# A change to a kernel

A Trainium2 kernel in raw Bass. Each change is traced through the code before it is run; then its result is given, and at the end why.

## The inputs

From the reference program:

~~~python
D_MODEL = 1024
BATCH = 1
SEQ = 256
DEPTH = 2
FOX_HEADS = 8
FOX_HEAD_DIM = 64
MLA_HEADS = 8
MLA_Q_RANK = 256
MLA_KV_RANK = 128
MLA_NOPE_DIM = 64
MLA_ROPE_DIM = 32
MLA_V_DIM = 64
ROPE_THETA = 10000.0
DN_HEADS = 8
DN_HEAD_DIM = 64
DN_CONV_WIDTH = 4
DN_CHUNK = 64
D_FF = 2816
Q_BLOCK = 128
N_BRANCH = 3
NORM_EPS = 1e-6
FOX_WIDTH = FOX_HEADS * FOX_HEAD_DIM
MLA_QK_DIM = MLA_NOPE_DIM + MLA_ROPE_DIM
MLA_WIDTH = MLA_HEADS * MLA_V_DIM
DN_WIDTH = DN_HEADS * DN_HEAD_DIM
IN_WIDTHS = (FOX_WIDTH, FOX_WIDTH, FOX_WIDTH, FOX_HEADS,
             MLA_Q_RANK, MLA_KV_RANK, MLA_ROPE_DIM,
             DN_WIDTH, DN_WIDTH, DN_WIDTH, DN_WIDTH, DN_HEADS, DN_HEADS,
             N_BRANCH * D_MODEL)
N_IN = sum(IN_WIDTHS)
CTX_LEN = 256
GRID_W = 64
HEAD_DIM = 64
AXIS_DIM = HEAD_DIM // 2
ATTN_WIDTH = D_MODEL // 2
N_Q_HEADS = ATTN_WIDTH // HEAD_DIM
N_KV_HEADS = N_Q_HEADS // 4
KV_WIDTH = N_KV_HEADS * HEAD_DIM
FOURIER_WIDTH = D_MODEL // 4
FOURIER_GROUP = 64
def setup_inputs(seed=0):
    out = dict(first_inputs(seed))
    for name, value in second_inputs(seed + 1).items():
        if name != "x":
            out[name + "_2"] = value
    return out
def setup_inputs(seed=0):
    import zlib
    import numpy as np
    out = dict(_drawn_inputs(seed))
    spreads = {}
    factors = {'mla_q_norm': 3.885,
     'ctx_2': 3.888,
     'norm1_g_2': 8.0,
     'norm2_g_2': 4.58,
     'q_norm_g_2': 8.0,
     'k_norm_g_2': 8.0,
     'gmlp_v_g_2': 8.0,
     'b_spatial_2': 8.0}
    for name, (base, spread) in spreads.items():
        noise = np.random.default_rng([zlib.crc32(name.encode()), seed]).standard_normal(out[name].shape)
        drawn = base * np.exp(spread * noise) if base else spread * noise
        out[name] = jnp.asarray(drawn.astype(out[name].dtype))
    for name, factor in factors.items():
        out[name] = (out[name] * factor).astype(out[name].dtype)
    return out
~~~

## The kernel

This version passes the check below. Parts that the changes do not touch are left out, as marked.

~~~python
from contextlib import ExitStack
import numpy as np
import concourse.bass as bass
from concourse import mybir
F32 = mybir.dt.float32
BF16 = mybir.dt.bfloat16
I32 = mybir.dt.int32
ALU = mybir.AluOpType
ACT = mybir.ActivationFunctionType
AX_X = mybir.AxisListType.X
EXP_LN = "natural_log_exp_and_others"
P = 128
T = 256
TT = T // P
D = 1024
KD = D // P
DEPTH = 2
FF = 2816
KF = FF // P
# ... lines 20 to 24 left out
HD = 64
CHUNK = 64
CHUNKS = T // CHUNK
TAPS = 4
EPS = 1e-6
NEG = -1e30
LEVELS = (1, 2, 4, 8, 16, 32)
SLOTS = 3
FULL = 8 * 512
FOX_SCALE = HD ** -0.5
MLA_SCALE = 96 ** -0.5
TURN = 2 * np.pi
TURN_PARTS = (6.28125, 2.0 ** -22 * round((TURN - 6.28125) * 2.0 ** 22))
TURN_PARTS += (TURN - sum(TURN_PARTS),)
ROUND = 1.5 * 2.0 ** 23
HALF_TURN, QUARTER_TURN = 3.1415925, float(np.float32(np.pi / 2))
FFN_UP, FFN_DOWN = GU_GROUPS, 6
FFN_MU = FFN_UP + FFN_DOWN
TWO_UP, TWO_DOWN = 8, 8
TWO_MU = TWO_UP + TWO_DOWN
# ... lines 45 to 50 stand in the diff
FFN_GROUPS = [("gu", FULL, 0)] * FFN_UP + [("down", 2 * n * 512, 0) for _ in range(2) for n in DOWN_HALF]
MIX_GROUPS = ([(n, FULL, 2) for n in ("lat", "fq", "fk", "fv", "dq", "dk", "dv")]
              + [("uqkv", 2 * 1024 + 2 * 512, 8), ("dz", FULL, 2)]
              + [("gate", FULL, 2), ("br", 4 * 512, 2)] * 6 + [("out", FULL, 2)] * 2)
ONE_GROUPS = FFN_GROUPS + MIX_GROUPS + FFN_GROUPS
TWO_GROUPS = ([("q", FULL, 2), ("kuv", FULL, 2), ("fg", FULL, 2)] + [("out", FULL, 2)] * 2
              + [("m1", FULL, 0)] * TWO_UP + [("m2", FULL, 0)] * TWO_DOWN)
TWOA_GROUPS = [("fg", FULL, 3) if g[0] == "fg" else g for g in TWO_GROUPS]
TWOA_GROUPS[4] = ("out", FULL, 3)
SECTIONS = {"load": (1, []), "one": (DEPTH, ONE_GROUPS), "cload": (1, []), "ctx": (1, TWO_GROUPS),
            "twoa": (1, TWOA_GROUPS), "two": (1, TWO_GROUPS)}
ADA_TURN = 12
def places(groups):
    seen, unit, out = {}, 0, {}
    for n, (name, width, units) in enumerate(groups):
        i = seen.get(name, 0)
        seen[name] = i + 1
# ... lines 68 to 70 left out
GROUP = {s: places(g) for s, (_, g) in SECTIONS.items()}
UNITS = {s: sum(g[2] for g in gs) for s, (_, gs) in SECTIONS.items()}
# ... lines 73 to 84 left out
    out, seen, at = {}, {}, 0
# ... lines 86 to 91 left out
FFN_STREAM = ([("gu", FULL)] * GU_GROUPS + [("block", KF * P), ("ada", FULL), ("block", KF * P)] * 4 + [("ada", FULL)])
MIX_STREAM = ([(n, FULL) for n in ("lat", "fq", "fk", "fv", "dq", "dk", "dv")]
              + [("uq", 2 * 1024), ("uk", 512), ("uv", 512), ("dz", FULL)]
              + [("gate", FULL), ("br", 4 * 512)] * 6 + [("out", FULL), ("ada", FULL)] * 2)
TWO_STREAM = ([(n, FULL) for n in ("q", "kuv", "fg")] + [("out", FULL)] * 2 + [("m1", FULL)] * TWO_UP
              + [("block", KF2 * P)] * KD)
STREAM = {"load": ({}, 0), "cload": ({}, 0), "one": stream_places(FFN_STREAM + MIX_STREAM + FFN_STREAM),
          "ctx": stream_places(TWO_STREAM), "kv": stream_places([("kuv", FULL)]),
          "twoa": stream_places(TWO_STREAM), "two": stream_places(TWO_STREAM)}
def one_order():
    def lin(name, *parts):
        return [("lin", (name, i)) for i in parts]
    def one(*names):
        return [(n[:-1].removesuffix("_"), int(n[-1])) for n in names]
# ... lines 106 to 160 left out
def spots(order):
    at, out, uses = 0, {}, [0, 0, 0]
    last = 2
    for step in order:
# ... lines 165 to 167 left out
        for _ in range(n):
# ... lines 169 to 173 left out
SPOT, SPOTS, SPOT_USES = {}, {}, {}
# ... lines 175 to 178 left out
V_FFN1, V_MIX, V_FFN2, V_BGATE, V_QN, V_KVN = 0, 8, 16, 24, 48, 50
# ... lines 180 to 193 left out
class Signal:
    def __init__(self, handle, counts, first=0):
        counts.setdefault("twoa", counts.get("two", 0))
        self.handle, self.counts, self.start, at = handle, counts, {}, first
        for sec, (turns, _) in SECTIONS.items():
            self.start[sec] = at
            at += turns * counts.get(sec, 0)
    def at(self, c, k):
        return self.handle, self.counts.get(c.sec, 0) * c.turn + (self.start[c.sec] + k)
# ... lines 203 to 205 left out
def build(nc, stream, x_in, ctx_in, cond, positions, vec1, vec2, bada, consts, tables, out):
    with ExitStack() as ctx:
        def sb(name, shape, dt=F32):
            return ctx.enter_context(nc.sbuf_tensor(name, shape, dt))
        def sem(name):
            return ctx.enter_context(nc.semaphore(name))
        def signal(name, first=0, **counts):
            return Signal(sem(name), counts, first)
        slot = [sb(f"weights{s}", [P, FULL]) for s in range(SLOTS)]
        xT = sb("residual", [P, KD, T])
# ... lines 216 to 226 left out
        ones = sb("ones", [P, P])
# ... lines 228 to 230 left out
        vqv = sb("fox_values_mla_qk_mla_values", [P, FULL])
# ... lines 232 to 298 left out
        spot = ctx.enter_context(nc.psum_tensor("spots", [P, 6, 512], F32))
# ... lines 300 to 303 left out
        w_bank, v_bank = spot[:, 4, 0:T], spot[:, 5, 0:T]
# ... lines 305 to 309 left out
        loaded = [signal(f"weights_loaded{s}", **{k: 16 * loads_of(SECTIONS[k][1], s) for k in SECTIONS})
# ... lines 311 to 328 left out
        final_made = sem("final_norm_made")
        final_squares, final_sums, final_rstd = sem("final_squares_made"), sem("final_squares_summed"), sem("final_rstd_made")
        keys_loaded = sem("second_key_weights_loaded")
        kv_scaled, kv_normed = sem("second_key_input_scaled"), sem("second_key_input_normed")
# ... lines 333 to 336 left out
        vec_here = signal("vectors_loaded", one=16)
# ... lines 338 to 353 left out
        merged_made = signal("branches_merged", one=4)
        qk_scaled = signal("qk_normed", ctx=1, twoa=2, two=1)
        qk_turned = signal("qk_turned", two=1)
        g_sums = signal("gmlp_sums_made", ctx=1, two=1)
        g_made = signal("gmlp_normed", ctx=1, two=1)
        mix_made = signal("gmlp_done", ctx=1, two=1)
        kept = signal("context_kept", ctx=2)
        given = signal("context_given", two=2)
        tables_here = sem("tables_loaded")
        vec_b_here = signal("second_vectors_loaded", ctx=32, twoa=16, two=0)
        ctx_here = sem("context_loaded")
        ctx_squares = sem("context_squares_made")
        cond_here = sem("condition_loaded")
        bias_here = sem("adaln_bias_loaded")
        cond_made = sem("condition_gate_made")
        consts_here = sem("constants_loaded")
        consts_made = sem("constants_made")
        ones_made = sem("ones_made")
        turn_here = sem("rotary_angles_made")
        turn_done = sem("rotary_tables_made")
        x_here = sem("residual_loaded")
        pos_here = sem("positions_loaded")
        stored = sem("output_stored")
        half_here = sem("first_weight_half_here")
        def unit(c, name, i, part=0):
            if name in UQKV:
                u = GROUP[c.sec]["uqkv", 0][1] + UQKV[name] + part
            else:
                u = GROUP[c.sec][name, i][1] + part
            return u, u % 2
        def taken(c, u):
            return lin_taken[u % 2].at(c, u // 2 + 1)
        def spot_of(c, step, i=0):
            n, s, _ = SPOT[c.sec][step][i]
            return n, spot[:, 2 * s:2 * s + 2, :], s
        def spot_use(c, step, i=0):
            _, s, use = SPOT[c.sec][step][i]
            return spot_taken[s].at(c, use + 1)
        def residual(c):
            return (ctx_res, ctx_rstd) if c.sec == "ctx" else (xT, rstd)
        def main(c):
            return c.sec in ("twoa", "two")
        def key_unit(c, part):
            return unit(c, "out", 1, 2)[0] if part else unit(c, "fg", 0, 2)[0]
# ... lines 398 to 416 left out
                w = w[:, :].rearrange("p (e k h m c) -> p h m e k c", e=2, k=n, h=2, m=2)
                return w[:, 0, :, 0], w[:, 0, :, 1], w[:, 1, :, 0], w[:, 1, :, 1]
            w = w[:, 0:8 * n * P].rearrange("p (h m k e c) -> p h m e k c", h=2, m=2, k=n, e=2)
            return w[:, 0, :, 0], w[:, 0, :, 1], w[:, 1, :, 0], w[:, 1, :, 1]
        def mu_sum(c, k):
            n = mu_half(c, k)
            return w_sum["one" if c.sec == "one" else "two"][k % 2][:, 0:2 * n * P].rearrange("p (m k c) -> p m k c", m=2, k=n)
        def mu_moving(c, which, k):
            if k < mu_up(c):
                return lambda kt: (act[:, kt, :], act[:, 4 + kt, :], kt)
            chunk = (k - mu_up(c)) % (3 if c.sec == "one" else 4)
            return lambda kt: (hT[:, 8 * chunk + 2 * kt, :], hT[:, 8 * chunk + 2 * kt + 1, :], 4 * chunk + kt)
        def mu_bank(c, which, k):
            return lin[:, (k + 1 + which) % 2 if c.sec == "one" else k % 2, 0:T]
        def mu_diffs(c, k):
            return x_diff if k < mu_up(c) else h_diff["one" if c.sec == "one" else "two"]
# ... lines 433 to 439 stand in the diff
                sp.sem_inc(signal_.handle, 1)
            base = 0
            for sec, (turns, groups) in SECTIONS.items():
                keys_at, size = STREAM["kv"]
                keys_at = base + keys_at["kuv", 0]
                base += size if sec == "twoa" else 0
                places_, size = STREAM[sec]
                names = [name for name, _ in GROUP[sec]]
                last = [u + g[2] for (_, u), g in zip(GROUP[sec].values(), groups)]
                def before(c, n):
                    if n < SLOTS:
                        return p3_done.at(c, n - (SLOTS - 1))
                    if groups[n - SLOTS][2]:
                        return lin_ready.at(c, last[n - SLOTS])
                    bases = MU_GROUP[sec]
                    which = len([b for b in bases if b <= n - SLOTS]) - 1
                    return p3_done.at(c, (MUS[sec] // len(bases)) * which + (n - SLOTS - bases[which]) + 1)
                def load_keys():
                    sp.wait_ge(*p3_done.at(Place("ctx"), TWO_UP + 7))
                    src = stream[bass.ds(keys_at, P * FULL)].rearrange("(p k c) -> p k c", p=P, k=KD)
                    sp.dma_start(kv_w[:, :, 0:P], src[:, :, 0:P]).then_inc(keys_loaded, 16)
                    sp.dma_start(kv_w[:, :, P:2 * P], src[:, :, 384:512]).then_inc(keys_loaded, 16)
                def load_small():
                    sp.dma_start(angle[:, 2, :].bitcast(I32), positions.to_broadcast([P, T])).then_inc(pos_here, 16)
                    sp.dma_start(cst[:, :], consts).then_inc(consts_here, 16)
                    sp.dma_start(cond_s, cond).then_inc(cond_here, 16)
                    sp.dma_start(bias_a, bada).then_inc(bias_here, 16)
                def load(n, start, wait):
                    (name, i), w, here = list(GROUP[sec])[n], slot[n % SLOTS], loaded[n % SLOTS]
                    sp.wait_ge(*wait)
                    if name == "down":
                        which, k = i // FFN_DOWN, i % FFN_DOWN
                        half, first = DOWN_HALF[k % 3], 8 * P * (k % 3)
                        pair = P * (2 * KF * P + FULL)
                        dst = w[:, 0:8 * half * P].rearrange("p (a o w) -> p a o w", a=2, o=2)
                        for o in range(2):
                            at = start + places_["block", 8 * which + 4 * (k // 3) + o]
                            rows_ = stream[bass.ds(at, 2 * pair)].rearrange("(a x) -> a x", a=2)[:, 0:P * KF * P]
                            sp.dma_start(dst[:, :, o, :], rows_.rearrange("a (p w) -> p a w", p=P)[
                                :, :, first:first + 2 * half * P]).then_inc(here.handle, 16)
                    elif name == "m2":
                        at, first = start + places_["block", 4 * (i // 4)], 8 * P * (i % 4)
                        rows_ = stream[bass.ds(at, 4 * P * KF2 * P)].rearrange("(a p w) -> p a w", a=4, p=P)
                        sp.dma_start(w[:, :].rearrange("p (a w) -> p a w", a=4), rows_[:, :, first:first + 8 * P]
                                     ).then_inc(here.handle, 16)
                    elif name == "uqkv":
                        at = 0
                        for part_, width in (("uq", 2 * 1024), ("uk", 512), ("uv", 512)):
                            sp.dma_start(w[:, at:at + width], stream[bass.ds(start + places_[part_, 0], P * width)].rearrange(
# ... lines 489 to 498 stand in the diff
                            "(p w) -> p w", p=P)).then_inc(here.handle, 16)
                if turns == 1:
                    for n in range(len(groups)):
                        load(n, base, before(Place(sec), n))
                        if (sec, n) == ("twoa", 1):
                            load_keys()
                else:
                    for l in range(turns):
                        for n in range(len(groups)):
                            load(n, l * size + base, before(Place(sec, l), n))
                            if (sec, l, n) == ("one", 0, 1):
                                load_small()
                base += turns * size
            c = Place("two")
            sp.wait_ge(*x_taken.at(c, TWO_UP + 4))
            sp.dma_start(out[:, 0:4, :], xT[:, 0:4, :]).then_inc(stored, 16)
            sp.wait_ge(*low_made.at(c, 1))
            sp.dma_start(out[:, 6:KD, :], xT[:, 6:KD, :]).then_inc(stored, 16)
            sp.wait_ge(*x_taken.at(c, TWO_MU))
            sp.dma_start(out[:, 4:6, :], xT[:, 4:6, :]).then_inc(stored, 16)
            sp.wait_ge(stored, 48)
        @block.gpsimd
        def _(pool):
# ... lines 522 to 529 left out
            pool.dma_start(vec[:, :], vec1[0]).then_inc(vec_here.handle, 16)
            for l in range(DEPTH - 1):
                pool.wait_ge(*normed.at(Place("one", l), 3 * KD))
                pool.dma_start(vec[:, :], vec1[bass.ds(l + 1, 1)].rearrange("a p v -> (a p) v")
                               ).then_inc(vec_here.handle, 16)
# ... lines 535 to 543 left out
            give(slice(0, 1))
# ... lines 545 to 549 left out
            give(slice(1, 2))
        @block.tensor
        def _(pe):
            def group(c, name, i=0, turns=0):
                n = GROUP[c.sec][name, i][0]
                pe.wait_ge(*loaded[n % SLOTS].at(c, (turns + loads_before(SECTIONS[c.sec][1], n)) * 16))
# ... lines 556 to 559 left out
            def free_spot(c, step, i=0):
                _, banks, s = spot_of(c, step, i)
                _, _, use = SPOT[c.sec][step][i]
# ... lines 563 to 571 left out
            def sum_begun(c):
                banks = free_spot(c, ("sum", 1))
                pe.wait_ge(*res_sums.at(c, 2))
                pe.matmul(banks[:, 0, 0:T], ones[:, :], part[:, :], start=True, stop=False, skip_group_check=True)
            def square_sums(c, i):
                banks = free_spot(c, ("sum", i))
                if (c.sec, i) == ("ctx", 2):
                    pe.wait_ge(final_sums, 1)
                    pe.matmul(banks[:, 0, 0:T], ones[:, :], act[:, 0, :], start=True, stop=False)
                    pe.matmul(banks[:, 0, 0:T], ones[:, :], act[:, 1, :], start=False, stop=True
# ... lines 582 to 593 left out
                if c.sec == "one" or i != 1:
                    mm = pe.matmul(banks[:, 0, 0:T], ones[:, :], ctx_part if context else part[:, :], start=True, stop=not late,
                                   skip_group_check=True)
                for n, kt in enumerate(late):
# ... lines 598 to 607 left out
                    mm = pe.matmul(banks[:, 0, 0:T], ones[:, :], sq[:, kt, :], start=False, stop=(n == len(late) - 1),
                                   skip_group_check=True)
# ... lines 610 to 620 left out
            def multiply(c, which):
# ... lines 622 to 624 left out
                before = (which or c.sec != "one")
                pe.wait_ge(*lin_taken[0].at(c, halves[c.sec] if before else 0))
                if not (c.sec == "one" and which):
                    pe.wait_ge(*lin_taken[1].at(c, halves[c.sec] if before else 0))
                pe.wait_ge(*spot_taken[2].at(c, SPOT_USES[c.sec][2] if before else 0))
                def quarter(dst, weights, n, moving, first):
                    for m in range(2):
                        for kt in range(n):
                            mm = pe.matmul(dst[:, m * P:m * P + P], weights[:, m, kt, :], moving(kt),
                                           start=(first and m == 0 and kt == 0), stop=(kt == n - 1), skip_group_check=True)
                    return mm
                def normed_tile(k, kt, tile):
                    if k == 0:
                        whole = kt >= 4 and c.sec == "one" and c.turn and not which
                        pe.wait_ge(*normed.at(c, norms + (KD if whole else kt + 1)))
                    return tile
                def raw(k):
                    n_group = MU_GROUP[c.sec][which] + k
                    opening = (c.sec, c.turn, n_group) == ("one", 0, 0)
                    if opening:
                        pe.wait_ge(half_here, 16)
                    else:
                        pe.wait_ge(*loaded[n_group % SLOTS].at(c, loads_before(SECTIONS[c.sec][1], n_group) * 16))
                    (a11, a12, _, _), n = mu_quarters(c, which, k), mu_half(c, k)
                    moving = mu_moving(c, which, k)
                    if k >= up:
                        units = DOWN_HALF if c.sec == "one" else (2,) * 4
                        chunk = (k - up) % len(units)
                        pe.wait_ge(*hidden_made.at(c, up * which + sum(units[:chunk + 1])))
                    pe.wait_ge(*x_taken.at(c, base + k - 1))
                    if k == 1 and c.sec == "one" and which:
                        pe.wait_ge(*lin_taken[1].at(c, halves[c.sec]))
# ... lines 657 to 663 stand in the diff
                    if k == 0 and c.sec == "one":
                        square_sums(*input_sum(c, which))
                def middle(k):
                    (a11, _, a21, _), n = mu_quarters(c, which, k), mu_half(c, k)
                    moving, (t1, t2, _) = mu_moving(c, which, k), mu_diffs(c, k)
                    if k == 0:
                        pe.wait_ge(*x_diffs.at(c, 4 * which + 2))
                    pe.wait_ge(*c1_kept.at(c, base + k + 1))
                    pe.wait_ge(*sums_made.at(c, 4 * (base + k) + 3))
                    quarter(mu_bank(c, which, k), a11, n, lambda kt: t2[:, moving(kt)[2], :], False).then_inc(p6_done.handle, 1)
                    if k == 0:
                        pe.wait_ge(*x_diffs.at(c, 4 * which + 4))
                    pe.wait_ge(*c21_made.at(c, base + k))
                    quarter(v_bank, a21, n, lambda kt: moving(kt)[0][:, P:T], True).then_inc(p7_done.handle, 1)
                    pe.wait_ge(*u2_kept.at(c, base + k + 1))
                    quarter(mu_bank(c, which, k), mu_sum(c, k), n, lambda kt: t1[:, moving(kt)[2], :], False
                            ).then_inc(p5_done.handle, 1)
                def end(k):
                    (_, a12, _, a22), n = mu_quarters(c, which, k), mu_half(c, k)
                    moving, (_, _, t4) = mu_moving(c, which, k), mu_diffs(c, k)
# ... lines 684 to 705 left out
            def plain(c, name, i, part):
                u, _ = unit(c, name, i, part)
# ... lines 708 to 710 left out
                if name == "lat":
                    pe.wait_ge(*x_taken.at(c, FFN_MU - 1 + part))
                    for m in range(2):
                        for n, kt in enumerate((0, 1, 2, 3, 6, 7, 4, 5)):
# ... lines 715 to 736 left out
            def dense_part(c, name, i, part, first, end):
# ... lines 738 to 740 left out
                for quarter in range(first, end):
                    m, k0 = quarter // 2, 4 * (quarter % 2)
                    for kt in range(k0, k0 + 4):
                        col = kt * 512 + (2 * part + m) * P
                        mm = pe.matmul(dst[:, m * T:m * T + T], w[:, col:col + P], act[:, kt, :], start=(kt == 0),
                                       stop=(kt == KD - 1), skip_group_check=True)
                if end == 4:
                    mm.then_inc(lin_ready.handle, 1)
            def latnorm(c):
                banks = free_spot(c, ("latnorm", 0))
                pe.wait_ge(*squares.at(c, 1))
                pe.matmul(banks[:, 0, 0:T], ones[:, :], sq[:, 0, :], start=True, stop=False)
                pe.matmul(banks[:, 0, 0:T], ones[:, :], sq[:, 1, :], start=False, stop=True)
                pe.matmul(banks[:, 0, T:2 * T], ones[:, :], sq[:, 2, :], start=True, stop=True
                          ).then_inc(spot_ready.handle, 1)
            def rows(c):
                banks = free_spot(c, ("rowcols", 0))
                pe.wait_ge(*rows_done.at(c, 1))
                for t in range(TT):
                    tok = slice(t * P, t * P + P)
# ... lines 761 to 770 left out
            def scores(c, i):
# ... lines 772 to 786 left out
                for (t, e), dst in zip(tiles, parts):
                    rows_, keys = slice(HD * e, HD * e + HD), (P, T)[t]
                    pe.matmul(dst, qk[rows_, p, t * P:t * P + P], qk[rows_, 4 + p, 0:keys], start=(t == 0), stop=False,
                              skip_group_check=True)
                for e in range(2):
                    diagonal = banks[:, e, :].rearrange("p (t c) -> p t c", t=2)[:, :, 0:P]
                    pe.matmul(diagonal, identb[:, :], causal[:, :].unsqueeze(1).to_broadcast([P, 2, P]), start=False,
                              stop=False, skip_group_check=True)
                for (t, e), dst in zip(tiles, parts):
                    keys = (P, T)[t]
                    if fox:
                        mm = pe.matmul(dst, head_row(2 * p + e).to_broadcast([ROWS, P]),
                                       row[ROWA:ROWA + ROWS, 1, 0:keys], start=False, stop=True, skip_group_check=True)
                    else:
                        mm = pe.matmul(dst, qr[HD * e:HD * e + 32, p, t * P:t * P + P], kr[HD * e:HD * e + 32, 0:keys],
                                       start=False, stop=True, skip_group_check=True)
# ... lines 803 to 811 left out
            def values(c, i):
# ... lines 813 to 819 left out
                for at, keys, b in ((0, 0, 0), (P, 0, 1), (P, 1, 2)):
                    for e in range(2):
                        col = (2 * p + e) * HD
                        mm = pe.matmul(banks[HD * e:HD * e + HD, 0, at:at + P], vn[:, keys, col:col + HD],
                                       probT[:, i % 2, e, b * P:b * P + P], start=(keys == 0), stop=(b != 1),
                                       skip_group_check=True)
# ... lines 826 to 863 left out
            def decay_heads(c, t):
                _, banks, _ = spot_of(c, ("pairs", t))
                return [banks[:, e, :].rearrange("p (q c) -> p q c", q=PAIRS) for e in range(2)], slice(t * P, t * P + P)
            def pairs(c, t):
                free_spot(c, ("pairs", t))
                heads, tok = decay_heads(c, t)
                for e in range(2):
                    pe.matmul(heads[e], identb[:, :], delta_mask[:, :].unsqueeze(1).to_broadcast([P, PAIRS, P]),
                              start=True, stop=False, skip_group_check=True)
                for e in range(2):
                    first = ROWA + H + e
                    ones_ = cst[ROWA:ROWA + ROWS, first:first + H - e:2].unsqueeze(2).to_broadcast([ROWS, PAIRS, P])
                    pe.matmul(heads[e], row[ROWA:ROWA + ROWS, 1, tok], ones_, start=False, stop=False,
                              skip_group_check=True)
            def decay(c, t):
                heads, tok = decay_heads(c, t)
                for e in range(2):
                    for q in range(PAIRS):
                        mm = pe.matmul(heads[e][:, q, :], head_row(H + 2 * q + e).to_broadcast([ROWS, P]),
                                       row[ROWA:ROWA + ROWS, 2, tok], start=False, stop=True, skip_group_check=True)
                mm.then_inc(spot_ready.handle, 1)
            def pairwise(c, name, rhs, t):
# ... lines 886 to 888 left out
                tok = slice(t * P, t * P + P)
                for p in range(PAIRS):
                    for e in range(2):
                        half = slice(HD * e, HD * e + HD)
                        mm = pe.matmul(banks[:, e, p * P:p * P + P], qkv[half, 4 + p, tok], rhs[half, p, tok],
                                       start=True, stop=True)
                mm.then_inc(spot_ready.handle, 1)
            def chunk_products(banks, lhs, rhs):
                for n in range(2):
                    for e in range(2):
                        for p in range(PAIRS):
                            for k in range(2):
                                t, rows_ = (n + k) % 2, slice(CHUNK * k, CHUNK * k + CHUNK)
                                col = (PAIRS * e + p) * CHUNK
                                mm = pe.matmul(banks[rows_, t, col:col + CHUNK], lhs[rows_, t, e, p, :],
                                               stacked[rows_, :] if rhs is None else rhs[rows_, t, e, p, :],
# ... lines 905 to 922 left out
            def wu(c):
                taken_spot(c, ("level", 5), 0)
                banks = free_spot(c, ("wu", 0), 0)
                for p in range(PAIRS):
                    for t in range(TT):
                        for e in range(2):
                            for k in range(2):
                                rows_, at = slice(CHUNK * k, CHUNK * k + CHUNK), (TT * p + t) * CHUNK
                                col = (2 * p + e) * HD
                                mm = pe.matmul(banks[HD * e:HD * e + HD, k, at:at + CHUNK], kbe[rows_, t, col:col + HD],
                                               inv_t[rows_, t, e, p, :], start=True, stop=True)
                mm.then_inc(spot_ready.handle, 1)
                banks = free_spot(c, ("wu", 0), 1)
                for n in range(2):
                    for h in range(H):
                        for k in range(2):
                            t, rows_ = (n + k) % 2, slice(CHUNK * k, CHUNK * k + CHUNK)
                            mm = pe.matmul(banks[rows_, t, h * HD:h * HD + HD], inv_t[rows_, t, h % 2, h // 2, :],
                                           vb[rows_, t, h * HD:h * HD + HD], start=True, stop=True)
                mm.then_inc(spot_ready.handle, 1)
            def scan_v(c, k):
# ... lines 944 to 947 left out
                half = slice(HD * (k % 2), HD * (k % 2) + HD)
                for p in range(PAIRS):
                    mm = pe.matmul(banks[half, 0, p * P:p * P + P], w_t[:, p, k * CHUNK:(k + 1) * CHUNK],
                                   state[:, p, :], start=True, stop=True)
                mm.then_inc(spot_ready.handle, 1)
            def scan_s(c, k):
# ... lines 954 to 956 left out
                for p in range(PAIRS):
                    pe.matmul(banks[:, 0, p * CHUNK:(p + 1) * CHUNK], state[:, p, :],
                              q_dec[:, p, k * CHUNK:(k + 1) * CHUNK], start=(p == 0), stop=False, skip_group_check=True)
                for p in range(PAIRS):
                    for e in range(2):
                        h = 2 * p + e
                        mm = pe.matmul(banks[HD * e:HD * e + HD, 0, p * CHUNK:(p + 1) * CHUNK],
                                  vnew[:, h * HD:h * HD + HD], qk_t[:, t, e, p, r:r + CHUNK],
                                       start=False, stop=True, skip_group_check=True)
# ... lines 966 to 1021 left out
            def plain_two(c, name, part):
                u, _ = unit(c, name, 0, part)
# ... lines 1024 to 1059 left out
            def scores_two(c, i):
                p, tok = i // 2, slice(i % 2 * P, i % 2 * P + P)
# ... lines 1062 to 1067 left out
                for e in range(2):
                    half = slice(HD * e, HD * e + HD)
                    mm = pe.matmul(banks[:, e, 0:2 * T - first], qk_m[half, p, tok], keys[half, p // 2, first:],
# ... lines 1071 to 1080 left out
            def values_two(c, i):
# ... lines 1082 to 1084 left out
                for b in range(n):
                    for e in range(2):
                        mm = pe.matmul(banks[HD * e:HD * e + HD, 0, 0:P], vals[:, first + b, i // 4 * HD:i // 4 * HD + HD],
                                       probT2[:, e, b * P:b * P + P], start=(b == 0), stop=(b == n - 1),
                                       skip_group_check=True)
# ... lines 1090 to 1149 left out
            def out_tile(dst, w, i, m, kt, first, last):
                return pe.matmul(dst[:, m * T:m * T + T], w[:, kt * 512 + (2 * (i % 2) + m) * P:kt * 512 + (2 * (i % 2) + m + 1) * P],
                                 o_att[:, kt, :], start=first, stop=last, skip_group_check=True)
# ... lines 1153 to 1177 left out
                        mm = product(dst[:, m * T:m * T + T], w, KD, 512, (2 * (i % 2) + m) * P, o_att)
                mm.then_inc(lin_ready.handle, 1)
            def two(c, order):
                for step, i in order:
                    if step == "sum":
                        square_sums(c, i)
                    elif step == "lin":
                        plain_two(c, *i)
                    elif step in ("scores", "turn", "values", "out", "early"):
                        {"scores": scores_two, "turn": turn_two, "values": values_two, "out": out_two,
                         "early": early}[step](c, i)
                    elif step == "csum":
                        pe.wait_ge(*c21_made.at(Place("ctx"), TWO_MU))
                        square_sums(Place("ctx"), 1)
                    elif step == "klin":
                        key_product(c, i)
                    elif step not in ("norm", "squares", "soft", "gsum", "gmul", "knormed", "ksquare"):
# ... lines 1195 to 1200 stand in the diff
                if l == 0:
                    pe.wait_ge(consts_made, 1)
                mixer(c)
                multiply(c, 1)
            pe.wait_ge(tables_here, 16)
            two(Place("ctx"), CTX)
            two(Place("twoa"), TWOA)
            two(Place("two"), TWO)
        @block.scalar
        def _(act_e):
            e_ = act_e
            def activate(dst, src, func, **kw):
                return nc.scalar.activation(dst, src, func, **kw)
            def wait_spot(c, step, i=0):
                n, banks, s = spot_of(c, step, i)
                e_.wait_ge(*spot_ready.at(c, n + 1))
# ... lines 1217 to 1229 left out
            def res_root(c, i, here=False):
                if not here:
# ... lines 1232 to 1239 left out
            def load_ada(c, i):
# ... lines 1241 to 1248 left out
                e_.dma_start(vqv[:, :], stream[bass.ds(c.turn * size + places_["ada", i], P * FULL)].rearrange(
                    "(p w) -> p w", p=P)).then_inc(ada_loaded.handle, 16)
            def multiply(c, which):
# ... lines 1252 to 1270 left out
                for k in range(count):
# ... lines 1272 to 1292 left out
                    if (c.sec, k) == ("ctx", FINAL_AT + 1):
                        e_.wait_ge(final_made, KD)
                        for half in (slice(0, 4), slice(4, KD)):
                            activate(act[:, half, :], xT[:, half, :], ACT.Square).then_inc(final_squares, 1)
# ... lines 1297 to 1302 left out
                    if last_layer(c) and which and k == CONTEXT_AT:
                        e_.wait_ge(ctx_here, 16)
                        for half in (slice(0, 4), slice(4, KD)):
                            activate(act[:, half, :], ctx_res[:, half, :], ACT.Square).then_inc(ctx_squares, 1)
# ... lines 1307 to 1372 left out
            def rows(c):
                e_.wait_ge(*vec_here.at(c, 16))
                e_.wait_ge(*rows_abs.at(c, 1))
                a, b = slice(ROWA, ROWA + ROWS), slice(ROWB, ROWB + H)
# ... lines 1377 to 1384 left out
            def scores(c, i):
# ... lines 1386 to 1389 left out
                for e in range(2):
                    for t, cols_ in enumerate((slice(0, P), slice(P, P + T))):
# ... lines 1392 to 1547 left out
            def two(c, order):
                for step, i in order:
# ... lines 1550 to 1557 left out
                        continue
                    elif step in ("knormed", "klin", "ksquare", "kvnorm", "kvdup"):
                        second_keys(c, step, i)
                    elif step == "sum":
                        for k in range(4):
                            square_piece(c, k)
                        res_root(c, 0)
                    elif step == "lin":
                        lin_two(c, *i)
                    elif step == "scores":
                        scores_two(c, i)
                    elif step == "turn":
                        if i:
                            e_.wait_ge(*spot_ready.at(c, SPOT[c.sec]["values", i - 1][0][0] + 1))
                        banks, free = wait_spot(c, ("turn", i))
                        n = 2 * T if main(c) else T
                        activate(probT2[:, :, 0:n], banks[:, :, 0:n], ACT.Copy).then_inc(free, 1)
# ... lines 1575 to 1582 stand in the diff
                multiply(c, 0)
                mixer(c)
                multiply(c, 1)
            two(Place("ctx"), CTX)
            e_.wait_ge(*kept.at(Place("twoa"), 0))
            two(Place("twoa"), TWOA)
            two(Place("two"), TWO)
        @block.vector
        def _(ve):
            def wait_spot(c, step, i=0):
                n, banks, s = spot_of(c, step, i)
                ve.wait_ge(*spot_ready.at(c, n + 1))
                return banks, spot_taken[s].handle
            def wait_unit(c, u, before=0):
                ve.wait_ge(*lin_ready.at(c, before + u + 1))
                return lin[:, u % 2, :], lin_taken[u % 2].handle
            def two(tile):
                return tile.rearrange("p (a t) -> p a t", a=2)
            def gained(dst, gain, tiles):
                for kt in tiles:
                    ve.tensor_scalar(dst[:, kt, :], xT[:, kt, :], vec[:, gain + kt:gain + kt + 1], None, ALU.mult
                                     ).then_inc(normed.handle, 1)
# ... lines 1605 to 1647 left out
            def folded_angles():
                for piece in TURN_PARTS:
                    ve.scalar_tensor_tensor(angle[:, 3, :], angle[:, 4, :], -piece, angle[:, 3, :], ALU.mult, ALU.add)
# ... lines 1651 to 1667 left out
            def early_sums(c, which, k):
                n_group = MU_GROUP[c.sec][which] + k
                a11, _, a21, a22 = mu_quarters(c, which, k)
                ve.wait_ge(*loaded[n_group % SLOTS].at(c, loads_before(SECTIONS[c.sec][1], n_group) * 16))
                ve.tensor_tensor(mu_sum(c, k), a21, a22, ALU.add).then_inc(sums_made.handle, 1)
                ve.tensor_tensor(a21, a11, a21, ALU.subtract).then_inc(sums_made.handle, 1)
            def multiply(c, which):
# ... lines 1675 to 1684 left out
                    ve.tensor_tensor(a11, mu_sum(c, k), a11, ALU.subtract).then_inc(sums_made.handle, 1)
                def sum_four(k):
                    a11, a12, _, _ = mu_quarters(c, which, k)
                    ve.drain()
                    ve.wait_ge(*p2_done.at(c, base + k + 1))
                    ve.tensor_tensor(a12, a12, a11, ALU.subtract).then_inc(sums_made.handle, 1)
                def add_to(tiles, tok, src, m0):
                    if first:
                        return ve.scalar_tensor_tensor(res[:, m0:m0 + tiles, tok], src, 0.5, res[:, m0:m0 + tiles, tok],
                                                       ALU.mult, ALU.add)
                    for m in range(tiles):
                        ins = ve.scalar_tensor_tensor(res[:, m0 + m, tok], src[:, m, :], cur_of[c.sec][:, 40 + m0 + m:41 + m0 + m],
                                                      res[:, m0 + m, tok], ALU.mult, ALU.add)
                    return ins
                t1, t2, t4 = x_diff
                low, high, tok0, tok1 = act[:, 0:4, :], act[:, 4:8, :], slice(0, P), slice(P, T)
                def second_difference():
# ... lines 1702 to 1716 stand in the diff
                else:
                    norm_two(c, 1, range(7))
                    ve.wait_ge(*normed.at(c, KD + 4))
                    first_difference()
                    norm_two(c, 1, range(7, KD))
                    ve.wait_ge(*normed.at(c, 2 * KD))
                    second_difference()
                sum_two(0)
                ve.tensor_tensor(low[:, :, tok1], high[:, :, tok1], low[:, :, tok1], ALU.subtract).then_inc(x_diffs.handle, 1)
                if first and which == 0:
                    before, i = input_sum(c, which)
                    wait_spot(before, ("sum", i))
                ve.tensor_tensor(t4, high[:, :, tok0], t2, ALU.subtract).then_inc(x_diffs.handle, 1)
                sum_four(0)
                h1, h2, h4 = h_diff["one" if first else "two"]
                for k in range(count):
# ... lines 1733 to 1736 left out
                    ve.tensor_tensor(c11, w_bank, c1s[k % 2], ALU.add).then_inc(c11_made.handle, 1)
# ... lines 1738 to 1762 left out
                    if k >= up:
                        ve.drain()
                        ins = add_to(2, slice(0, T), c2, m0 + 2)
                        if k == count - 1:
                            ins.then_inc(low_made.handle, 1)
                            if first and which == 0:
                                ve.drain()
                                gained(mix_in, V_MIX, (6, 7))
                            elif next_layer:
                                ve.drain()
                                gained(act, V_FFN1, (6, 7))
                        ve.wait_ge(*p3_done.at(c, base + k + 1))
                        add_to(2, tok1, halves_of(x_bank), m0).then_inc(x_taken.handle, 1)
                        if k == up + downs and c.sec != "two":
                            add_four(c, (2 * which) if first else 1)
                            if first and which == 0:
                                gained(mix_in, V_MIX, range(4))
                            elif next_layer:
                                ve.wait_ge(*vec_here.at(next_layer, 16))
                                gained(act, V_FFN1, range(4))
                                ve.drain()
                                first_difference()
                        if k == count - 1 and first and which == 0:
                            ve.drain()
                            gained(mix_in, V_MIX, (4, 5))
                        elif k == count - 1 and next_layer:
                            ve.drain()
                            gained(act, V_FFN1, (4, 5))
                    elif first:
                        ve.drain()
                        tiles = hT[:, 2 * k:2 * k + 2, :]
                        ve.tensor_tensor(c2, c2, scale_of(slice(0, T), 2), ALU.mult)
# ... lines 1795 to 1810 left out
                    else:
                        ve.drain()
                        tiles, d = hT[:, 4 * k:4 * k + 4, :], slice(2 * k, 2 * k + 2)
# ... lines 1814 to 1826 left out
                    if (c.sec, k) == ("ctx", FINAL_AT):
                        ve.wait_ge(*res_rstd.at(c, 0))
                        for kt in range(KD):
                            ve.scalar_tensor_tensor(xT[:, kt, :], xT[:, kt, :], cst[:, C_FINAL + kt:C_FINAL + kt + 1],
# ... lines 1831 to 1853 left out
            def plain(c, name, part):
                u = unit(c, name, 0, part)[0]
                if name == "lat":
                    src, free = wait_unit(c, u)
                    ve.tensor_tensor(lat[:, 2 * part:2 * part + 2, :], two(src), scale_of(slice(0, T), 2), ALU.mult
# ... lines 1859 to 1872 left out
            def rows(c):
                a, b = slice(ROWA, ROWA + ROWS), slice(ROWB, ROWB + H)
# ... lines 1875 to 1916 left out
            def scores(c, i):
                banks, _ = wait_spot(c, ("scores", i))
                for t, cols_ in enumerate((slice(0, P), slice(P, P + T))):
                    ins = ve.tensor_reduce(mx[:, i % 2, t, :], banks[:, :, cols_], AX_X, ALU.max, negate=True)
                ins.then_inc(max_made.handle, 1)
            def normalise(c, i):
# ... lines 1923 to 1925 left out
                for t, cols_ in enumerate((slice(0, P), slice(P, P + T))):
# ... lines 1927 to 1981 left out
            def kk_decay(c, t):
# ... lines 1983 to 1985 left out
                for k in range(2):
                    own = slice(CHUNK * k, CHUNK * k + CHUNK)
# ... lines 1988 to 2017 left out
            def scan_v(c, k):
                banks, free = wait_spot(c, ("scan_v", k))
                half = slice(HD * (k % 2), HD * (k % 2) + HD)
                ve.tensor_tensor(vnew[half, :], kbe[half, k // 2, :], banks[half, 0, :], ALU.subtract).then_inc(free, 1)
# ... lines 2022 to 2060 left out
            def mix_out(c, i):
                src, free = wait_unit(c, unit(c, "out", i // 2, i % 2)[0])
                ve.tensor_tensor(xT[:, 2 * i:2 * i + 2, :], xT[:, 2 * i:2 * i + 2, :], two(src), ALU.add
                                 ).then_inc(free, 1)
                ve.drain()
                gained(act, V_FFN2, (2 * i, 2 * i + 1))
# ... lines 2067 to 2179 left out
            def two_pass(c, order):
                n = 2 * T if main(c) else T
                for step, i in order:
# ... lines 2183 to 2188 left out
                    elif step == "scores":
                        banks, _ = wait_spot(c, ("scores", i))
# ... lines 2191 to 2221 left out
            ve.memset(ones[:, :], 1.0).then_inc(ones_made, 1)
# ... lines 2223 to 2268 left out
def vectors_one(i):
    out = np.zeros((DEPTH, P, NV), np.float32)
    for at, name in ((V_FFN1, "ffn1_norm"), (V_MIX, "mix_norm"), (V_FFN2, "ffn2_norm"), (V_BGATE, "b_gate"),
# ... lines 2272 to 2279 left out
def constants():
# ... lines 2281 to 2288 left out
    for n, s in enumerate(LEVELS):
# ... lines 2290 to 2296 left out
    for at in (0, 16, 64, 80):
# ... lines 2298 to 2315 left out
    at = np.stack([n // 64, n % 64]).astype(np.float32)
# ... lines 2317 to 2338 left out
def laid_out(i):
# ... lines 2340 to 2346 left out
    return {"stream": np.concatenate([p.ravel() for p in parts]), "x_in": tokens(i["x"][0]),
# ... lines 2348 to 2362 left out
~~~

## The check

Each version is built for the chip and then run in the instruction-level simulator with its race detector on. The run must end, and the outputs must be finite and agree with the reference within bounds. A version can fail by a data race, a semaphore race, a deadlock, NaN or inf, wrong values, a read of memory that it has not written, or a refusal by the build. The simulator fills memory that was never written with NaN and refuses most reads of bytes that still belong to an earlier tile. The race detector takes semaphore waits and drains, with what follows from them, as order. Queue order serves between TensorE's matmuls and transposes, except in the row-tile case below; on another engine it does not order a compute instruction's write after an earlier compute instruction's read, whatever the distance. It also counts as data races, when nothing orders them, two engines on one PSUM bank and 32-partition quadrant, reads included; two matmuls from different row tiles of one tiling mode into one bank and quadrant; and two Pool instructions in which different Q7 cores both read or both write the same 16 partitions, the cores being counted from each operand's start partition. A wait on an engine's compute instruction covers its earlier compute instructions. Most reads of SBUF or PSUM bytes last written under another tensor's name are refused, padding included.

## Change 1, to the kernel above

~~~diff
--- before.py
+++ after.py
@@ -45,6 +45,7 @@
 ADA_AT = (1, 4, 7, 10, 13, 16)
 ADA_FIRST = (3, 5, 8, 10, 13, 16)
 ADAS = len(ADA_AT)
+WARM = 18
 ROTARY_AT = FFN_UP
 CONTEXT_AT = FFN_UP + 1
 DOWN_HALF = (4, 4, 3)
@@ -433,7 +434,7 @@
         block = ctx.enter_context(nc.Block())
         @block.sync
         def _(sp):
-            sp.dma_start(xT[:, :, :], x_in).then_inc(x_here, 16)
+            sp.dma_start(xT[:, 0:4, :], x_in[:, 0:4, :]).then_inc(x_here, 16)
             sp.sem_inc(p3_done.handle, SLOTS)
             sp.sem_inc(x_taken.handle, 2)
             for signal_ in (*lin_taken, *spot_taken, spot_ready, c11_made, c21_made):
@@ -489,10 +490,13 @@
                                 "(p w) -> p w", p=P)).then_inc(here.handle, 16)
                             at += width
                     elif n == 0 and start == 0:
-                        half = FULL // 2
                         rows_ = stream[bass.ds(places_[name, i], P * FULL)].rearrange("(p w) -> p w", p=P)
-                        sp.dma_start(w[:, 0:half], rows_[:, 0:half]).then_inc(half_here, 16)
-                        sp.dma_start(w[:, half:FULL], rows_[:, half:FULL]).then_inc(here.handle, 16)
+                        src, dst = (t.rearrange("p (e k h c) -> p h e k c", e=2, k=4, h=2) for t in (rows_, w[:, :]))
+                        sp.dma_start(dst[:, 0, 0], src[:, 0, 0]).then_inc(half_here, 16)
+                        sp.dma_start(xT[:, 4:KD, :], x_in[:, 4:KD, :]).then_inc(x_here, 16)
+                        sp.dma_start(dst[:, 0, 1], src[:, 0, 1]).then_inc(half_here, 16)
+                        sp.dma_start(dst[:, 1, 0], src[:, 1, 0]).then_inc(half_here, 16)
+                        sp.dma_start(dst[:, 1, 1], src[:, 1, 1]).then_inc(here.handle, 16)
                     else:
                         width = groups[n][1]
                         sp.dma_start(w[:, 0:width], stream[bass.ds(start + places_[name, i], P * width)].rearrange(
@@ -657,7 +661,7 @@
                     quarter(mu_bank(c, which, k), a11, n, lambda kt: normed_tile(k, kt, moving(kt)[0][:, 0:P]), True
                             ).then_inc(p1_done.handle, 1)
                     if opening:
-                        pe.wait_ge(*loaded[0].at(c, 16))
+                        pe.wait_ge(half_here, 32)
                     pe.wait_ge(*c11_made.at(c, base + k))
                     quarter(w_bank, a12, n, lambda kt: normed_tile(k, 4 + kt, moving(kt)[1][:, 0:P]), True
                             ).then_inc(p2_done.handle, 1)
@@ -1195,6 +1199,8 @@
                         rest_two(c, step)
                 multiply(c, 0)
             pe.wait_ge(ones_made, 1)
+            for _ in range(WARM):
+                pe.matmul(w_bank[:, 0:P], ones[:, :], ones[:, :], start=True, stop=True, skip_group_check=True)
             for l in range(DEPTH):
                 c = Place("one", l)
                 multiply(c, 0)
@@ -1575,8 +1581,8 @@
                     else:
                         rest_two(c, step)
                 multiply(c, 0)
-            e_.wait_ge(x_here, 16)
-            for half in (slice(0, 4), slice(4, KD)):
+            for n, half in enumerate((slice(0, 4), slice(4, KD))):
+                e_.wait_ge(x_here, 16 * (n + 1))
                 activate(sq[:, half, :], xT[:, half, :], ACT.Square).then_inc(res_squares.handle, 1)
             for l in range(DEPTH):
                 c = Place("one", l)
@@ -1702,15 +1708,17 @@
                     ve.tensor_tensor(t2, high[:, :, tok1], t1, ALU.subtract).then_inc(x_diffs.handle, 1)
                 ve.drain()
                 if first and which == 0 and c.turn == 0:
+                    ve.wait_ge(*vec_here.at(c, 16))
                     ve.wait_ge(x_here, 16)
-                    ve.wait_ge(*vec_here.at(c, 16))
-                    gained(act, V_FFN1, range(KD))
+                    gained(act, V_FFN1, range(4))
+                    ve.wait_ge(x_here, 32)
+                    gained(act, V_FFN1, range(4, KD))
                     add_four(Place("load"), 0)
                     ve.drain()
                     first_difference()
                     ve.drain()
                     second_difference()
-                    ve.wait_ge(half_here, 16)
+                    ve.wait_ge(half_here, 48)
                     early_sums(c, 0, 0)
                 elif first:
                     second_difference()
~~~

### Trace

1. Hunks in the diff's order.
 - Constant `WARM = 18`, used by TensorE.
 - SP: the first residual DMA shrinks from all of `xT` to `xT[:, 0:4, :]`, still +16 on `x_here`.
 - SP `load`, branch `n == 0 and start == 0`: two weight halves become four quadrant DMAs of slot 0. Three add 16 each to `half_here` and the last adds 16 to `here` (`loaded[0]`). A second residual DMA for `xT[:, 4:KD, :]`, +16 on `x_here`, sits between them.
 - PE `raw`: the second opening wait changes from `loaded[0]` to `half_here` at 32.
 - PE prologue: 18 fp32 matmuls of `ones` into `w_bank[:, 0:P]`, PSUM bank 4 of `spot`.
 - ACT: the squares wait `x_here` at 16, then at 32.
 - DVE: `gained` on tiles 0 to 3 after 16, tiles 4 to 7 after 32; `early_sums` after `half_here` at 48.

2. Shapes of the quadrant DMAs. `FULL` is 4096, so "p (e k h c)" with e=2, k=4, h=2 gives c=256. `mu_quarters` splits a `gu` slot as "p (e k h m c)" with m=2, hence 128 columns per m, and the same h and e axes. Its returns are a11 = h0,e0; a12 = h0,e1; a21 = h1,e0; a22 = h1,e1. The DMAs `[:, 0, 0]`, `[:, 0, 1]`, `[:, 1, 0]`, `[:, 1, 1]` are therefore a11, a12, a21, a22 in that order. Source and destination are both [128, 4, 256] with a contiguous last dim, so partitions come from dim 0 alone. All 4096 columns are written. Legal and complete.

3. Does the branch run once? `start` is `l * size + base`. Section "load" has no groups and size 0, so "one" begins with base 0, and only l=0, n=0 meets the test. At l=1 start is `size`, and later sections have a positive base. Totals are `x_here` 32 and `half_here` 48 among printed increments, so every new threshold is reachable. SP's `before` for n=0 asks `p3_done` at -2 plus the first value; SP itself adds `SLOTS` = 3 earlier. No new cycle arises.

4. Warm matmuls. `ones` is fp32 [128,128], and PE waits `ones_made` at 1 after the memset. The output is 128 fp32 columns in one bank, K=128 and M=128, all one full tile, so no row tiles differ. Could the first real product in `w_bank` accumulate on their residue? It is `quarter(w_bank, a12, ..., True)`, whose first matmul has start=True; start clears the bits of the whole bank, and later columns with clear bits overwrite. Could DVE be reading bank 4 meanwhile? Its read in `ve.tensor_tensor(c11, w_bank, c1s[k % 2], ALU.add)` belongs to a product that PE issues after the warm loop; the wait is in omitted lines. No printed access to bank 4 runs during the prologue.

5. PE no longer waits `loaded[0]` in `raw(0)`. Who covers a22? In `early_sums`, DVE waits `loaded[n_group % SLOTS]` before adding a21 and a22, then increments `sums_made`. PE in `middle(0)` waits `sums_made` at `4 * (base + k) + 3`, after that DVE work. Anything PE later reads from a22 follows that wait. This dropped wait is covered transitively.

6. DVE's in-place writes: `early_sums` writes a21 from a11 and a21. It needs both loaded, and `half_here` at 48 is the full sum of all three DMAs, so no mixture of partial completions can reach it. This threshold is exact. Likewise `x_here` at 32 is the full sum for the residual. The totals are safe; the intermediate thresholds need separate treatment.

7. `x_here` at 16. SP issues `sp.dma_start(xT[:, 0:4, :], x_in[:, 0:4, :]).then_inc(x_here, 16)` and later `sp.dma_start(xT[:, 4:KD, :], x_in[:, 4:KD, :]).then_inc(x_here, 16)`. Between them stand `sem_inc` calls, the n=0 wait that SP's own increments satisfy, and the a11 DMA. No SP wait on `x_here` separates them, so both are in flight. Is 16 proof that the first landed? Each DMA posts +1 per participating engine. With 128 partitions k is 16, so 16 may be, say, 12 from the first and 4 from the second. The Trainium skill's DMA page says that two DMAs in flight on one semaphore can fill the count early, and that completion is not FIFO per issuing engine. ACT then does `e_.wait_ge(x_here, 16 * (n + 1))` with n=0 and squares `xT[:, 0:4, :]`, while DVE does `ve.wait_ge(x_here, 16)` and `gained(act, V_FFN1, range(4))`. Either increment can meet the wait.

8. Could another wait close it? DVE's `ve.wait_ge(*vec_here.at(c, 16))` concerns a Pool DMA of `vec` and says nothing of `xT`. ACT has no other printed wait before its first square. Before the change there was one DMA on `x_here`, so 16 was unambiguous; that property is gone.

9. `half_here` repeats the pattern. Three DMAs go out with only a residual DMA between the first two. PE waits 16, then reads a11; it waits 32, then reads a12. At 16 the count may mix a11, a12 and a21; at 32 it may hold a21's increments in place of some of a12's. `pe.wait_ge(*x_taken.at(c, base + k - 1))` and the `normed` waits order PE after DVE and after the residual, never after a particular weight DMA. Earlier, `half_here` carried one DMA and `here` the other, so each had its own count. PE's p1 also precedes DVE's wait at 48 with no edge from it.

10. Does any wait on SP stop the later increments from being issued before those consumers wait? The four quadrant DMAs and the residual DMA are consecutive statements without a `wait_ge`. Nothing on PE, ACT or DVE gates them.

11. Weighing. Shapes, totals, the warm matmuls and the dropped `loaded[0]` wait hold. The fault is structural: intermediate thresholds on `x_here` (16) and `half_here` (16, 32) over unordered DMAs. It does not depend on luck in timing, because a detector that examines increments against waits sees it on any schedule. The unprotected reads of `xT`, a11 and a12 are its consequence and could be named a data race instead, but the ambiguous wait comes first. The forecast is a semaphore race, met first at `x_here` 16 or `half_here` 16. The remaining doubt is whether DMAs on one queue are credited with order, which the stated order rules do not grant.

Verdict before the run: it fails with a semaphore race (chance of passing: 12 in 100).

### Result

The version failed with a semaphore race.

~~~text
SemaphoreRace: Activation (I-14045) waits for semaphore $183 residual_loaded >= 16, which can be met by SP (I-52) (incremented it to 16) and also by SP (I-65) (incremented it to 32): on hardware the wait may pass after either.
~~~

## Trying a fix

Step 7 found this fault. "residual_loaded" is `x_here`, and "SP (I-52)" and "SP (I-65)" fit its two residual DMAs, either able to lift the count to ACT's 16. Step 9 finds the same slip on `half_here` at 16 and 32. Each DMA consumed separately needs its own semaphore.

~~~diff
--- before.py
+++ after.py
@@ -374,7 +374,9 @@
         turn_done = sem("rotary_tables_made")
         x_here = sem("residual_loaded")
+        x_high_here = sem("residual_high_loaded")
         pos_here = sem("positions_loaded")
         stored = sem("output_stored")
         half_here = sem("first_weight_half_here")
+        cross_here, lower_here = sem("first_weight_cross_here"), sem("first_weight_lower_here")
         def unit(c, name, i, part=0):
             if name in UQKV:
@@ -494,7 +496,7 @@
                         src, dst = (t.rearrange("p (e k h c) -> p h e k c", e=2, k=4, h=2) for t in (rows_, w[:, :]))
                         sp.dma_start(dst[:, 0, 0], src[:, 0, 0]).then_inc(half_here, 16)
-                        sp.dma_start(xT[:, 4:KD, :], x_in[:, 4:KD, :]).then_inc(x_here, 16)
-                        sp.dma_start(dst[:, 0, 1], src[:, 0, 1]).then_inc(half_here, 16)
-                        sp.dma_start(dst[:, 1, 0], src[:, 1, 0]).then_inc(half_here, 16)
+                        sp.dma_start(xT[:, 4:KD, :], x_in[:, 4:KD, :]).then_inc(x_high_here, 16)
+                        sp.dma_start(dst[:, 0, 1], src[:, 0, 1]).then_inc(cross_here, 16)
+                        sp.dma_start(dst[:, 1, 0], src[:, 1, 0]).then_inc(lower_here, 16)
                         sp.dma_start(dst[:, 1, 1], src[:, 1, 1]).then_inc(here.handle, 16)
                     else:
@@ -662,5 +664,5 @@
                             ).then_inc(p1_done.handle, 1)
                     if opening:
-                        pe.wait_ge(half_here, 32)
+                        pe.wait_ge(cross_here, 16)
                     pe.wait_ge(*c11_made.at(c, base + k))
                     quarter(w_bank, a12, n, lambda kt: normed_tile(k, 4 + kt, moving(kt)[1][:, 0:P]), True
@@ -1582,6 +1584,6 @@
                         rest_two(c, step)
                 multiply(c, 0)
-            for n, half in enumerate((slice(0, 4), slice(4, KD))):
-                e_.wait_ge(x_here, 16 * (n + 1))
+            for here, half in ((x_here, slice(0, 4)), (x_high_here, slice(4, KD))):
+                e_.wait_ge(here, 16)
                 activate(sq[:, half, :], xT[:, half, :], ACT.Square).then_inc(res_squares.handle, 1)
             for l in range(DEPTH):
@@ -1712,5 +1714,5 @@
                     ve.wait_ge(x_here, 16)
                     gained(act, V_FFN1, range(4))
-                    ve.wait_ge(x_here, 32)
+                    ve.wait_ge(x_high_here, 16)
                     gained(act, V_FFN1, range(4, KD))
                     add_four(Place("load"), 0)
@@ -1719,5 +1721,6 @@
                     ve.drain()
                     second_difference()
-                    ve.wait_ge(half_here, 48)
+                    ve.wait_ge(half_here, 16)
+                    ve.wait_ge(lower_here, 16)
                     early_sums(c, 0, 0)
                 elif first:
~~~

Each changed semaphore now receives one DMA's 16, so every printed wait has a single source. DVE waits for a11 and a21 before `early_sums`; its later a12 update follows PE's `p2_done`, which follows the wait on `cross_here`, and a22 stays behind `loaded[0]`. Three more semaphores must fit the budget, and a left-out user of `x_here` or `half_here` could rely on the old totals. Both risks look small, so a pass is likely. Chance of passing: 87 in 100.

The patched version passed the check.

The pass confirms that separate semaphores cure the fault. The split loads and the early waits stay, and nothing of the change is given up. The split of `half_here` was not tested alone, and the patched version was not run on a chip. The forecast's "every printed wait has a single source" is too wide: `sp.wait_ge(stored, 48)` counts three DMAs, safely, because 48 is their full sum. The try's "Each DMA consumed separately needs its own semaphore" is too strict: a shared semaphore also serves where the later increment is ordered after the wait or after the increments that the wait counted.

## Why change 1 failed

Between DMAs that share a semaphore, an increment that a wait did not count is safe only when it is ordered after the wait or after the increments counted. Here the second residual DMA was ordered after neither. The Trainium skill's DMA page reports stale reads on trn2 where two DMAs in flight share a semaphore, so a chip can compute from stale bytes too. Before the change, one DMA filled all of `xT` and one fed `half_here`.

The trace in hindsight. Step 7 decided it and holds. Step 9 is right about the waits on `half_here`, though no run names that fault, and the patched version no longer has it. Its remark that the `x_taken` wait orders PE after DVE does not fit the opening: at `base + k - 1` = -1 SP's own `sp.sem_inc(x_taken.handle, 2)` appears to meet it (the signal's first value is left out), so the order comes from the `normed` waits. The result settles the doubt in step 11: DMAs issued on one SP queue get no credit for order at this wait. Step 4 leaned on left-out lines for DVE's wait before its `w_bank` read. The patched version keeps the warm matmuls, so the check accepts them.

To carry over. When one DMA is split into pieces that still share a semaphore, check every wait below the full sum: unless the later DMA is issued only after the earlier one has been waited for, or after the wait itself has passed, either wait for the full sum or give the pieces that are awaited separately semaphores of their own.
